# A change to a kernel

A Trainium2 kernel in raw Bass. Each change is traced through the code before it is run; then its result is given, and at the end why.

## The inputs

From the reference program:

~~~python
D_MODEL = 2048
BATCH = 1
SEQ = 128
DEPTH = 1
DEC_BATCH = 1
DEC_SEQ = 512
PAST_LEN = 128
GRID_W = 64
RW_HEADS = 16
RW_HEAD = 64
RW_DIM = RW_HEADS * RW_HEAD
DECAY_LORA = 64
AAA_LORA = 64
GATE_LORA = 128
RW_LN_EPS = 64e-5
HG_HEADS = 8
HG_DK = 128
HG_DV = 128
HG_KDIM = HG_HEADS * HG_DK
HG_VDIM = HG_HEADS * HG_DV
HG_CHUNK = 32
N_EXPERTS = 16
EXPERT_FF = 1024
CAPACITY_FACTOR = 2
NORM_EPS = 1e-6
N_MOD = 6
RW_COLS = 3 * RW_DIM + 2 * DECAY_LORA + 2 * AAA_LORA + GATE_LORA
HG_COLS = 3 * HG_KDIM + 2 * HG_VDIM
GATE_COLS = 2 * D_MODEL
IN_COLS = RW_COLS + HG_COLS + GATE_COLS
kernel_name = 'hybrid_rwkv7_hgrn2_ecmoe_diffusion_step'
_drawn_inputs = setup_inputs
def setup_inputs(seed: int = 0) -> dict:
    key = jax.random.key(seed)
    ks = iter(jax.random.split(key, 32))
    nrm = lambda shape, scale: jax.random.normal(next(ks), shape, jnp.float32) * scale
    uni = lambda shape, lo, hi: jax.random.uniform(next(ks), shape, jnp.float32, lo, hi)
    D = D_MODEL
    return {
        'x_prompt': nrm((BATCH, SEQ, D), 1.0),
        'x_sample': nrm((DEC_BATCH, DEC_SEQ, D), 1.0),
        'c': nrm((DEC_BATCH, D), 1.0),
        'state_rwkv': nrm((DEC_BATCH, DEPTH, 2, RW_HEADS, RW_HEAD, RW_HEAD), 0.5),
        'state_hgrn': nrm((DEC_BATCH, DEPTH, 2, HG_HEADS, HG_DK, HG_DV), 0.5),
        'c_ctx': nrm((D,), 1.0),
        'norm1_g': 1.0 + nrm((DEPTH, D), 0.02),
        'norm2_g': 1.0 + nrm((DEPTH, D), 0.02),
        'final_norm_g': 1.0 + nrm((D,), 0.02),
        'ada_w': nrm((DEPTH, D, N_MOD * D), D ** -0.5),
        'ada_b': nrm((DEPTH, N_MOD * D), 0.02),
        'w_in': nrm((DEPTH, D, IN_COLS), D ** -0.5),
        'rw_mu': uni((DEPTH, 2, RW_COLS), 0.0, 0.5),
        'rw_w0': uni((DEPTH, 2, RW_DIM), -5.0, 1.0),
        'rw_w2': nrm((DEPTH, 2, DECAY_LORA, RW_DIM), 0.5 * DECAY_LORA ** -0.5),
        'rw_a0': nrm((DEPTH, 2, RW_DIM), 0.5),
        'rw_a2': nrm((DEPTH, 2, AAA_LORA, RW_DIM), 0.5 * AAA_LORA ** -0.5),
        'rw_g2': nrm((DEPTH, GATE_LORA, RW_DIM), GATE_LORA ** -0.5),
        'rw_k_k': 0.85 + nrm((DEPTH, RW_DIM), 0.05),
        'rw_k_a': 1.0 + nrm((DEPTH, RW_DIM), 0.05),
        'rw_r_k': nrm((DEPTH, RW_HEADS, RW_HEAD), 0.1),
        'rw_ln_w': 1.0 + nrm((DEPTH, RW_DIM), 0.05),
        'rw_ln_b': nrm((DEPTH, RW_DIM), 0.02),
        'hg_lb': nrm((DEPTH + 1, 2, HG_KDIM), 1.0),
        'hg_norm_g': 1.0 + nrm((DEPTH, HG_VDIM), 0.02),
        'w_br_rwkv': nrm((DEPTH, RW_DIM, D), RW_DIM ** -0.5),
        'w_br_hgrn': nrm((DEPTH, HG_VDIM, D), HG_VDIM ** -0.5),
        'w_out': nrm((DEPTH, D, D), D ** -0.5),
        'moe_router': nrm((DEPTH, D, N_EXPERTS), D ** -0.5),
        'moe_w_gate': nrm((DEPTH, N_EXPERTS, D, EXPERT_FF), D ** -0.5),
        'moe_w_up': nrm((DEPTH, N_EXPERTS, D, EXPERT_FF), D ** -0.5),
        'moe_w_down': nrm((DEPTH, N_EXPERTS, EXPERT_FF, D), EXPERT_FF ** -0.5),
    }
def setup_inputs(seed=0):
    import zlib
    import numpy as np
    out = dict(_drawn_inputs(seed))
    spreads = {}
    factors = {'state_rwkv': 16.63,
     'state_hgrn': 8.0,
     'norm1_g': 2.673,
     'norm2_g': 3.02,
     'final_norm_g': 8.193,
     'rw_ln_w': 3.312,
     'rw_ln_b': 17.669,
     'hg_norm_g': 5.307}
    for name, (base, spread) in spreads.items():
        noise = np.random.default_rng([zlib.crc32(name.encode()), seed]).standard_normal(out[name].shape)
        drawn = base * np.exp(spread * noise) if base else spread * noise
        out[name] = jnp.asarray(drawn.astype(out[name].dtype))
    for name, factor in factors.items():
        out[name] = (out[name] * factor).astype(out[name].dtype)
    return out
~~~

## The kernel

This version passes the check below. Parts that the changes do not touch are left out, as marked.

~~~python
from contextlib import ExitStack, contextmanager
import math
import concourse.bass as bass
from concourse import mybir
P = 128
D = 2048
KT = D // P
NS, NP = 512, 128
T = NS + NP
TT = T // P
GRID_W = 64
RW_HEADS, RW_DIM = 16, 1024
PAIRS = RW_HEADS // 2
L = 64
NCH = T // L
BL = L // 2
HG_HEADS = 8
# ... lines 18 to 22 left out
CAP_S, CAP_P = 2 * NS // NE, 2 * NP // NE
# ... lines 24 to 37 left out
    before = nc.snapshot_sems()
# ... lines 39 to 46 left out
def stage_modulation(nc, I, S):
    with ExitStack() as ctx:
        sb = lambda name, shape, dt=F32: ctx.enter_context(nc.sbuf_tensor(name, shape, dt))
        sg = lambda name: nc.alloc_semaphore("ad_" + name)
        RING, KH, BANKS = 4, KT // 2, 3
# ... lines 52 to 61 left out
        ps = ctx.enter_context(nc.psum_tensor("psA", [P, 8, 512], F32))
# ... lines 63 to 68 left out
        block = ctx.enter_context(nc.Block())
        @block.sync
        def _(sp):
# ... lines 72 to 104 left out
            for i in range(3):
                c = 3 * RW_DIM + i * P
                sp.dma_start(S["slots"][i][:, :, :], I["w_in"][0].rearrange("(k p) n -> p k n", p=P)[:, :, c:c + P])\
                    .then_inc(S["wlora_in"], 16)
        @block.gpsimd
        def _(pool):
# ... lines 111 to 132 left out
            pool.sem_inc(s_const, 1)
# ... lines 134 to 199 left out
        def _(dve):
# ... lines 201 to 219 left out
            for i in range(4):
# ... lines 221 to 227 left out
                dve.sem_inc(s_modT, 1)
                link(nc.vector.scalar_tensor_tensor(out=A1[:, js, :], in0=modT[:, KT + 4 * i:KT + 4 * i + 4, :], scalar=1.0,
                                                    in1=bcast(ptab[:, 2, G1 + 4 * i:G1 + 4 * i + 4], 2, 2), op0=ALU.add, op1=ALU.mult))
                for j in range(4 * i, 4 * i + 4):
                    dve.wait_ge(s_xT, j + 1)
                    b = 4 + 2 * (j % 2)
                    nc.vector.tensor_scalar(S["hT"][:, j, 0:NS], ps[:, b, :], A1[:, j, 0:1], modT[:, j, 0:1],
                                            ALU.mult, ALU.add).then_inc(s_h, 1)
                    nc.vector.tensor_scalar(S["hT"][:, j, NS:T], ps[:, b + 1, 0:NP], A1[:, j, 1:2], modT[:, j, 1:2],
# ... lines 237 to 239 left out
HALF = T // 2
# ... lines 241 to 280 left out
def mix_neighbours(nc, link, out, raw, c, mu0, mu1):
    link(nc.vector.tensor_scalar(out, raw, c, None, ALU.mult))
    for cut, w in ((slice(0, NS), GRID_W), (slice(NS, T), NP)):
# ... lines 284 to 294 left out
def stage_lora(nc, I, S):
    with ExitStack() as ctx:
        sb = lambda name, shape, dt=F32: ctx.enter_context(nc.sbuf_tensor(name, shape, dt))
        sg = lambda name: nc.alloc_semaphore(name)
        w = S["slots"]
        raw = S["raw"]
        cl = sb("clora", [P, 3])
        ps = ctx.enter_context(nc.psum_tensor("psL", [P, 8, 512], F32))
        s_p, s_raw, s_v, s_mix, s_th = map(sg, (
            "lora_projected", "lora_raw", "lora_vec", "lora_mixed", "lora_tanh"))
        block = ctx.enter_context(nc.Block())
# ... lines 306 to 332 left out
        def _(dve):
# ... lines 334 to 345 left out
            dve.sem_inc(s_mix, 1)
            dve.wait_ge(s_th, 2)
            link(nc.vector.tensor_scalar(lora[:, 2, :], lora[:, 2, :], 0.5, 0.5, ALU.mult, ALU.add))
def stage_rwkv(nc, I, O, S):
    with ExitStack() as ctx:
        sb = lambda name, shape, dt=F32: ctx.enter_context(nc.sbuf_tensor(name, shape, dt))
# ... lines 352 to 357 left out
        SLOTS = 3
        w = S["slots"]
        raw, mix = S["raw"], sb("mix", [P, 3, T])
        kk, kds, ysum, outr = (sb(n, [P, T]) for n in ("kk", "kds", "ysum", "outr"))
        t1, t2, t3, t4, t5 = (sb(f"t{i}", [P, T]) for i in range(1, 6))
        lor = sb("lorasum", [P, 2, 2, T])
        gate = [sb(f"gate{i}", [P, T]) for i in range(2)]
# ... lines 365 to 382 left out
        ps = ctx.enter_context(nc.psum_tensor("psR", [P, 8, 512], F32))
        block = ctx.enter_context(nc.Block())
# ... lines 385 to 398 left out
        def tile_source(n):
            if n < 3:
                return n * RW_DIM
            r, i = divmod(n - 3, 7)
            if i < 4:
                return GATE0 + (4 * r + i) * P
            return HG0 + (i - 4) * HG_DIM if r == PAIRS - 1 else (i - 4) * RW_DIM + (r + 1) * P
        TILES = 3 + 7 * PAIRS
# ... lines 407 to 418 left out
        def _(sp):
            win = I["w_in"][0].rearrange("(k p) n -> p k n", p=P)
            for n in range(3, TILES):
                sp.wait_ge(sem("tile_done"), n - SLOTS + 1)
                c = tile_source(n)
                sp.dma_start(w[n % SLOTS][:, :, :], win[:, :, c:c + P]).then_inc(S["rw_in"][n % SLOTS], 16)
                if n >= 8 and (n - 8) % 7 == 0 and (n - 8) // 7 + 1 < PAIRS:
# ... lines 426 to 430 left out
            for i in (2, 0, 1):
                n = TILES + (i - TILES) % SLOTS
                sp.wait_ge(sem("tile_done"), n - SLOTS + 1)
# ... lines 434 to 436 left out
        def _(pool):
            for r in range(PAIRS):
# ... lines 439 to 466 left out
            for i in range(2):
                pool.wait_ge(sem(f"gate_out{i}"), 16 * 2 * PAIRS)
            pool.wait_ge(sem("final_out"), 32 * PAIRS)
            pool.wait_ge(sem("outr_out"), 16 * PAIRS)
        @block.tensor
        def _(pe):
            W = lambda name, n: pe.wait_ge(sem(name), n)
            done = [0]
            def fill(count):
                for p in range(done[0], min(done[0] + count, TILES * TILE)):
                    n, i = divmod(p, TILE)
                    h, k = divmod(i, KT)
                    if i == 0:
                        pe.wait_ge(S["rw_in"][n % SLOTS], 16 * (n // SLOTS + 1))
                        if n >= 2:
                            W("tile_taken", n - 1)
                    mm = nc.tensor.matmul(ps[:, 2 * (n % 2) + h, 0:HALF], w[n % SLOTS][:, k, :], S["hT"][:, k, h * HALF:(h + 1) * HALF],
# ... lines 484 to 487 left out
            def sums(lhsT, rhs, b):
# ... lines 489 to 542 left out
            def inverse(r):
# ... lines 544 to 550 left out
                for i in range(LEV):
                    for d in both:
                        for k, (c0, n) in enumerate(HALVES):
# ... lines 554 to 558 left out
                            for c in range(c0, c0 + n):
                                o = cols(4 + q % 4, n, 3 * BL)[:, c - c0, :]
                                if i == 0:
# ... lines 562 to 565 left out
                                    continue
# ... lines 567 to 599 left out
            def through_inverse(r):
# ... lines 601 to 605 left out
                W("tile_taken", min(first_gate(r) + 5, TILES))
# ... lines 607 to 658 left out
            for r in range(PAIRS):
# ... lines 660 to 675 left out
                sums(blockones, t3[:, :], 4).then_inc(sem("kk_sums"), 1)
# ... lines 677 to 696 left out
                sums(blockones, t1[:, :], 4).then_inc(sem("bonus_sums"), 1)
                sums(blockones, ysum[:, :], 6).then_inc(sem("mean_sums"), 1)
                fill(8)
                W("bonus_ready", r + 1)
                sums(g2[r % 2][:, 2, :], lora[:, 2, :], 4).then_inc(sem("gate_sums"), 1)
                W("y_centred", r + 1)
                W("y_squares", r + 1)
                sums(blockones, t2[:, :], 6).then_inc(sem("var_sums"), 1)
                fill(first_gate(r + 1) * TILE - done[0])
        @block.scalar
        def _(act):
# ... lines 708 to 722 left out
            for r in range(PAIRS):
# ... lines 724 to 733 left out
                A(Vn[0][:, :, :].rearrange("p c l -> p (c l)"), ps[:, 6:8, :].rearrange("p a n -> p (a n)")[:, 0:T], ACT.Copy).then_inc(sem("v_taken"), 1)
# ... lines 735 to 784 left out
                A(ysum[:, :], ps[:, 6:8, :].rearrange("p a n -> p (a n)")[:, 0:T], ACT.Copy).then_inc(sem("y_taken"), 1)
# ... lines 786 to 792 left out
        def _(dve):
# ... lines 794 to 803 left out
            for r in range(PAIRS):
                link(V.tensor_copy(pp[:, :], S["ptab"][:, 1, 0:120].rearrange("p (n e) -> p n e", e=PAIRS)[:, :, r]))
# ... lines 806 to 810 left out
                for i in range(3):
                    W("tile_taken", i + 1 if r == 0 else first_gate(r) - 3 + i + 1)
                    mix_neighbours(nc, link, mix[:, i, :], raw[:, i, :], dp[:, i:i + 1], pp[:, i:i + 1], pp[:, 3 + i:4 + i])
                    dve.sem_inc(sem("mixed"), 1)
# ... lines 815 to 848 left out
                dve.sem_inc(sem("raw_free"), 1)
# ... lines 850 to 913 left out
                for d in both:
# ... lines 915 to 919 left out
                    dve.sem_inc(sem("final_taken"), 1)
# ... lines 921 to 931 left out
                W("gate_sums", r + 1)
                if r:
                    W("outr_out", 16 * r)
                did(V.tensor_tensor(as_halves(outr[:, :]), as_halves(t4[:, :]), half_view(ps, 4), ALU.mult), "round_done", r + 1)
HLEV = (1, 2, 4, 8, 16, 32, 64)
HKINDS = 5
HB = 32
def stage_hgrn(nc, I, O, S):
    with ExitStack() as ctx:
        sb = lambda name, shape, dt=F32: ctx.enter_context(nc.sbuf_tensor(name, shape, dt))
        C = S["consts"]
        sems = {}
        def sem(name):
            if name not in sems:
                sems[name] = nc.alloc_semaphore("hg_" + name)
            return sems[name]
        w = S["slots"] + [sb(f"whg{i}", [P, KT, P]) for i in range(3, HKINDS)]
        halfraw = sb("halfraw", [P, 3, T])
        th = sb("hth", [P, 4, T])
        vT, gh = halfraw[:, 1, :], halfraw[:, 2, :]
        q, sgate = sb("hq", [P, T]), sb("sgate", [P, T])
        both = range(2)
        key, incl, excl = ([sb(f"{n}{d}", [P, T]) for d in both] for n in ("key", "incl", "excl"))
        qs, ks = ([sb(f"{n}{d}", [P, T]) for d in both] for n in ("qs", "ks"))
        att = sb("att", [P, TT, P])
        near = sb("attnear", [P, TT, HB])
        kn = [sb(f"kn{d}", [P, TT, P]) for d in both]
        vn = sb("vn", [P, TT, P])
        st = [sb(f"hst{d}", [P, TT - 1, P]) for d in both]
        fin = sb("hfin", [P, 2, P])
        o1, rt, osq = (S["raw"][:, i, :] for i in range(3))
        HAVE = 3
        w_in = S["hg_in"] + [sem(f"w_in{i}") for i in range(3, HKINDS)]
        lbp = sb("lbp", [P, 3, 16])
        NL = len(HLEV)
        NEAR = 1 + sum(1 for m in HLEV if 2 * m <= HB)
# ... lines 968 to 974 stand in the diff
        TILES = HG_HEADS * HKINDS
        def tok(b, c):
            return ps[:, b + c // 4, (c % 4) * P:(c % 4 + 1) * P]
        def seg(ap, m, half):
            return ap.rearrange("p (j a r) -> p j a r", a=2, r=m)[:, :, half, :]
        grams = lambda r, g: (NL + 1) * r + g + 1
        gram_bank = lambda g: 6 - 2 * (g % 2)
        def blocks_of(g):
            m = HLEV[g - 1] if g else 1
            if 2 * m <= HB:
                return HB, [(s, s) for s in quarter]
            w = m
            parts = [slice(w * i, w * i + w) for i in range(P // w)]
            return w, [(s, parts[i ^ 1]) for i, s in enumerate(parts)]
        @block.sync
        def _(sp):
            win = I["w_in"][0].rearrange("(k p) n -> p k n", p=P)
            s0 = lambda d: I["state_hgrn"][0, 0, d].rearrange("h k v -> (h k) v")
            s1 = lambda d: O["new_state_hgrn"][0, 0, d].rearrange("h k v -> (h k) v")
            def load(n):
                r, i = divmod(n, HKINDS)
                if r:
                    sp.wait_ge(sem("projected"), n - HKINDS + 1)
                c = HG0 + i * HG_DIM + r * P
                sp.dma_start(w[i][:, :, :], win[:, :, c:c + P]).then_inc(w_in[i], 16)
            for n in range(3, HKINDS):
                load(n)
            sp.dma_start(S["br"][:, 0], S["outr"].rearrange("n p t -> p n t")).then_inc(S["outr_in"], 16)
            for n in range(HKINDS + HAVE, 2 * HKINDS):
                load(n)
            for r in range(HG_HEADS):
                ahead = r + 2 < HG_HEADS
                if r:
                    sp.wait_ge(sem("states_used"), r)
                for d, c in ((0, 0), (1, TT - 2)):
                    sp.dma_start(st[d][:, c, :], s0(d)[r * P:(r + 1) * P, :]).then_inc(sem("s0_in"), 16)
# ... lines 1011 to 1018 left out
                if r == HG_HEADS - 2:
                    sp.wait_ge(sem("projected"), TILES)
                    merge_weights(sp, I, S, 0)
                    merge_weights(sp, I, S, 1)
            sp.wait_ge(sem("fin_out"), 32 * HG_HEADS)
        @block.gpsimd
        def _(pool):
# ... lines 1026 to 1030 left out
            link(nc.gpsimd.memset(hm[:, :, :], 0.0))
            link(nc.gpsimd.tensor_copy(hm[:, 0, :], C["ident"][:, :]))
            for l, m in enumerate(HLEV[:NEAR - 1]):
                nj = P // (2 * m)
                for d in both:
                    v = seg(hm[:, 1 + l, :], m, 1 - d)
                    link(nc.gpsimd.memset(v, 1.0))
                    link(nc.gpsimd.affine_select(out=v, in_=v, compare_op=ALU.is_ge, fill=0.0, base=-m * d,
                                                 pattern=[[-2 * m, nj], [0, m]], channel_multiplier=1))
                    link(nc.gpsimd.affine_select(out=v, in_=v, compare_op=ALU.is_ge, fill=0.0, base=m - 1 + m * d,
                                                 pattern=[[2 * m, nj], [0, m]], channel_multiplier=-1))
            for s in quarter:
                link(nc.gpsimd.tensor_copy(hn[s, :, :], hm[s, :, s]))
            pool.sem_inc(sem("masks_made"), 1)
            for r in range(HG_HEADS):
                pool.wait_ge(sem("att_taken"), (NL + 1) * r + NEAR)
                if r:
                    pool.wait_ge(sem("o_sums"), r)
                for s in quarter:
                    nc.gpsimd.tensor_copy(att[s, :, s], near[s, :, :]).then_inc(sem("near_placed"), 1)
        @block.tensor
        def _(pe):
            W = lambda name, n: pe.wait_ge(sem(name), n)
            ident = C["ident"][:, :]
            done = [HAVE * TILE]
            def fill(count):
                for p in range(done[0], min(done[0] + count, TILES * TILE)):
                    n, k2 = divmod(p, TILE)
                    h, k = divmod(k2, KT)
                    r, i = divmod(n, HKINDS)
                    b = 2 * (n % 2)
                    if k2 == 0:
                        pe.wait_ge(w_in[i], 16 * (r if i < HAVE else r + 1))
                        if n >= 2:
                            W("raw_taken", n - 1)
                    mm = nc.tensor.matmul(ps[:, b + h, 0:HALF], w[i][:, k, :], S["hT"][:, k, h * HALF:(h + 1) * HALF],
                                          start=(k == 0), stop=(k == KT - 1))
# ... lines 1068 to 1073 stand in the diff
                    for s, t in pairs:
                        mm = nc.tensor.matmul(ps[s, gram_bank(g), c * w:(c + 1) * w], k[:, c * P + s.start:c * P + s.stop],
                                              q[:, c * P + t.start:c * P + t.stop], start=True, stop=True)
                return mm
            pe.sem_inc(sem("projected"), HAVE)
            fill((HKINDS - HAVE) * TILE)
            for r in range(HG_HEADS):
                W("raw_taken", HKINDS * r + 4)
                if r:
                    W("o_scaled", r)
                for c in range(TT):
                    mm = nc.tensor.transpose(tok(4, c), vT[:, c * P:(c + 1) * P], ident)
                mm.then_inc(sem("v_turned"), 1)
                fill(18)
                W("diag_ready", r + 1)
                gram(0, qs[1], q).then_inc(sem("grams"), 1)
                W("vn_ready", r + 1)
                for l in range(NL):
                    W("scaled", 4 * (NL * r + l + 1))
                    if l:
# ... lines 1094 to 1099 stand in the diff
                        W("att_taken", (NL + 1) * (r + 1))
                    for c in range(TT):
                        mm = nc.tensor.transpose(tok(4 + 2 * d, c), ks[d][:, c * P:(c + 1) * P], ident)
                    mm.then_inc(sem("k_turned"), 1)
                fill(8)
                for d in both:
                    W("kn_ready", 2 * r + d + 1)
                    for c in range(TT):
# ... lines 1108 to 1113 stand in the diff
                    mm = nc.tensor.matmul(tok(4, c), vn[:, c, :], att[:, c, :], start=True, stop=(c == TT - 1))
                    if c < TT - 1:
                        for d in both:
# ... lines 1117 to 1122 stand in the diff
                mm.then_inc(sem("norm_sums"), 1)
                fill(min((r + 2) * HKINDS * TILE, TILES * TILE) - done[0])
        @block.scalar
        def _(act):
            W = lambda name, n: act.wait_ge(sem(name), n)
            A = nc.scalar.activation
            W("lb_diff", 1)
            A(lbp[:, 0, :], lbp[:, 0, :], ACT.Tanh, scale=0.5).then_inc(sem("lb_tanh"), 1)
            def take_raw(r, kinds):
                for i in kinds:
                    n = HKINDS * r + i
                    if n >= HAVE:
                        W("projected", n + 1)
                    if r:
                        W("raw_free", r)
                    src = half_view(ps, 2 * (n % 2)) if n >= HAVE else as_halves(S["raw"][:, i, :])
                    raw = {0: (0, 0.5), 3: (1, 1.0), 4: (2, 0.5)}.get(i)
                    tan = {0: 0, 1: 1, 2: 2, 4: 3}.get(i)
                    if tan is not None:
                        t = A(as_halves(th[:, tan, :]), src, ACT.Tanh, scale=0.5)
                    if raw is not None:
                        t = A(as_halves(halfraw[:, raw[0], :]), src, ACT.Copy, scale=raw[1])
                    t.then_inc(sem("raw_taken"), 1)
            take_raw(0, range(HKINDS))
            for r in range(HG_HEADS):
                last = r == HG_HEADS - 1
                W("v_turned", r + 1)
                A(vn[:, :, :].rearrange("p a b -> p (a b)"), wide(4), ACT.Copy).then_inc(sem("vn_ready"), 1)
                if not last:
                    take_raw(r + 1, range(3))
                for d in both:
                    W("k_turned", 2 * r + d + 1)
                    A(kn[d][:, :, :].rearrange("p a b -> p (a b)"), wide(4 + 2 * d), ACT.Copy).then_inc(sem("kn_ready"), 1)
                if not last:
                    take_raw(r + 1, (3,))
                W("o_sums", r + 1)
                A(osq[:, :], wide(4), ACT.Square).then_inc(sem("o_squares"), 1)
# ... lines 1160 to 1164 left out
        def _(dve):
# ... lines 1166 to 1184 left out
            for r in range(HG_HEADS):
                W("raw_taken", HKINDS * (r + 1))
# ... lines 1187 to 1200 left out
                dve.sem_inc(sem("raw_free"), 1)
# ... lines 1202 to 1208 left out
                def grow(l):
                    m = HLEV[l]
                    wide_t = lambda a: a.broadcast_to([P, T // (2 * m), m])
# ... lines 1212 to 1220 left out
                def take(g):
                    W("grams", grams(r, g))
                    w, pairs = blocks_of(g)
                    sums = ps[:, gram_bank(g), 0:TT * w].rearrange("p (c t) -> p c t", t=w)
                    if g < NEAR:
                        did(V.copy_predicated(near[:, :, :], i32(bcast(hn[:, g, :], TT, 1)), sums), "att_taken", grams(r, g))
                        return
                    for s, t in pairs:
                        ins = V.tensor_copy(att[s, :, t], sums[s])
                    did(ins, "att_taken", grams(r, g))
                scale(0)
                W("scaled", 4 * NL * r + 4)
                grow(0)
                if r:
                    W("near_placed", 4 * r)
                take(0)
                for l in range(NL):
                    if l + 1 < NL:
                        scale(l + 1)
                        W("scaled", 4 * (NL * r + l + 2))
                        grow(l + 1)
                    take(l + 1)
                for d in both:
                    V.tensor_tensor(ks[d][:, :], key[d][:, :], excl[d][:, :], ALU.mult).then_inc(sem("state_factors"), 1)
                    V.tensor_tensor(qs[d][:, :], q[:, :], incl[d][:, :], ALU.mult).then_inc(sem("state_factors"), 1)
                W("state_factors", 4 * (r + 1))
                W("s0_in", 32 * (r + 1))
                if r:
                    W("fin_out", 32 * r)
                for d in both:
                    W("kv_sums", 2 * r + d + 1)
                    did(V.tensor_copy(fin[:, d, :], tok(4 + 2 * d, TT - 1)), "fin_ready", 2 * r + d + 1)
                for j in range(TT - 2):
                    for d in both:
                        c, c2 = (j, j + 1) if d == 0 else (TT - 2 - j, TT - 3 - j)
                        e = c * P + (P - 1 if d == 0 else 0)
                        step(V.scalar_tensor_tensor(out=st[d][:, c2, :], in0=st[d][:, c, :], scalar=incl[d][:, e:e + 1],
                                                    in1=tok(4 + 2 * d, c), op0=ALU.mult, op1=ALU.add))
                    W("vector_line", line[0])
                dve.sem_inc(sem("states_ready"), 1)
                W("norm_root", r + 1)
                dve.sem_inc(sem("states_used"), 1)
                link(V.reciprocal(rt[:, :], rt[:, :]))
                did(V.tensor_tensor(o1[:, :], wide(4), rt[:, :], ALU.mult), "o_scaled", r + 1)
                did(V.scalar_tensor_tensor(out=S["br"][:, 1, r, :], in0=o1[:, :], scalar=S["ptab"][:, 2, HGN + r:HGN + r + 1], in1=sgate[:, :],
                                           op0=ALU.mult, op1=ALU.mult), "round_done", r + 1)
def merge_weights(sp, I, S, j):
# ... lines 1268 to 1273 stand in the diff
        sg = lambda name: ctx.enter_context(nc.semaphore("mg_" + name))
        SLOTS, RING, KQ = 2, 5, 4
        w, br = S["slots"], S["br"]
        th = [sb(f"gth{s}", [P, 2, T]) for s in range(SLOTS)]
        m1, m2 = (S["slots"][2][:, 5 * i:5 * i + 5, :].rearrange("p k n -> p (k n)") for i in range(2))
        spare = S["spare"]
        part = [spare[:, 512 * i:512 * i + 512] for i in range(2)]
        piece = [S["hT"][:, :, :].rearrange("p k t -> p (k t)")[:, i * 2048:(i + 1) * 2048].rearrange("p (k n) -> p k n", k=KQ)
                 for i in range(RING)]
        wideb = [spare[:, 1024:1536], S["slots"][2][:, 10:14, :].rearrange("p k n -> p (k n)")]
        GATES = {0: ("g1b", 0), 1: ("g1b", 1), 2: ("g1b", 2), 3: ("g1b", 3), 12: ("g2b", 0), 13: ("g2b", 1), 14: ("g2b", 2), 15: ("g2b", 3)}
# ... lines 1285 to 1291 stand in the diff
        s_wide = [sg(f"bias_in{i}") for i in range(2)]
# ... lines 1293 to 1306 stand in the diff
                for g in range(2):
                    sp.dma_start(th[j % SLOTS][:, g, :], S["gates"][j + g * KT]).then_inc(s_th[j % SLOTS], 16)
                c = 8 + j
                if j in GATES:
                    n = wides(j) - 1
                    if n >= 2:
                        sp.wait_ge(s_modT, folds([i for i in GATES if wides(i) == n - 1][0]))
                    sp.dma_start(wideb[n % 2][:, :], I["ada_b"][0, c * 512:(c + 1) * 512].partition_broadcast(P)).then_inc(s_wide[n % 2], 16)
                for q in range(KQ):
                    n = KQ * j + q
                    if n >= RING:
                        sp.wait_ge(s_used, n - RING + 1)
                    sp.dma_start(piece[n % RING], ada[:, q * KQ:(q + 1) * KQ, c * 512:(c + 1) * 512]).then_inc(s_ada[n % RING], 16)
        @block.tensor
        def _(pe):
            def fold(j, s=0):
                pe.wait_ge(s_part, j + 1)
                if j or s:
                    pe.wait_ge(s_modT, (folds(j - 1) if j else 0) + s)
                if j in GATES:
                    mm = nc.tensor.matmul(ps[:, 7, :], S["pickb"][:, s, :], part[j % 2][:, :], start=True, stop=True)
                else:
                    for c in range(4):
                        mm = nc.tensor.matmul(ps[:, 7, 2 * c:2 * c + 2], part[j % 2][:, c * P:(c + 1) * P], pick[:, :], start=True, stop=True)
                mm.then_inc(s_mod, 1)
            for j in range(KT):
                pe.wait_ge(s_w[j % SLOTS], 32 * (j // SLOTS + 1))
# ... lines 1334 to 1341 stand in the diff
                        mm = nc.tensor.matmul(PROMPT(j, g), lhsT, br[:, g, k, NS:T], start=(k == 0), stop=(k == PAIRS - 1))
                    mm.then_inc(s_branch, 1)
                if j:
                    fold(j - 1)
                for q in range(KQ):
                    n = KQ * j + q
                    pe.wait_ge(s_ada[n % RING], 16 * (n // RING + 1))
                    for t in range(4):
                        mm = nc.tensor.matmul(ps[32 * t:32 * t + 32, 6, :], cond[:, KQ * q + t, :], piece[n % RING][:, t, :],
                                              start=(q == 0), stop=(q == KQ - 1))
                    mm.then_inc(s_used, 1)
                if j - 1 in GATES:
                    fold(j - 1, 1)
            fold(KT - 1)
            fold(KT - 1, 1)
        @block.scalar
        def _(act):
            for j in range(KT):
                act.wait_ge(s_used, KQ * (j + 1))
                if j >= 2:
                    act.wait_ge(s_mod, folds(j - 2))
                nc.scalar.activation(part[j % 2][:, :], ps[:, 6, :], ACT.Copy).then_inc(s_part, 1)
        @block.vector
        def _(dve):
            def mod(j):
                c = 2 * KT + 4 * j
                if j in GATES:
                    name, i = GATES[j]
                    n = wides(j) - 1
                    dve.wait_ge(s_wide[n % 2], 16 * (n // 2 + 1))
                    for s in range(2):
                        dve.wait_ge(s_mod, (folds(j - 1) if j else 0) + s + 1)
                        nc.vector.scalar_tensor_tensor(out=S[name][:, s, i * 512:(i + 1) * 512], in0=wideb[n % 2][:, :], scalar=0.5,
                                                       in1=ps[:, 7, :], op0=ALU.mult, op1=ALU.add).then_inc(s_modT, 1)
                    return
                dve.wait_ge(s_mod, folds(j))
                nc.vector.tensor_tensor(modT[:, c:c + 4, :], ps[:, 7, 0:8].rearrange("p (n s) -> p n s", s=2),
                                        bcast(ptab[:, 0, c:c + 4], 2, 2), ALU.add).then_inc(s_modT, 1)
            for j in range(KT):
                s = j % SLOTS
                dve.wait_ge(s_th[s], 32 * (j // SLOTS + 1))
# ... lines 1383 to 1393 stand in the diff
                nc.vector.tensor_tensor(S["mergedT"][:, j, NS:T], th[s][:, 0, NS:T], th[s][:, 1, NS:T], ALU.add).then_inc(s_mix, 1)
                if j:
                    mod(j - 1)
            mod(KT - 1)
            dve.wait_ge(s_modT, folds(KT - 1))
            nc.vector.scalar_tensor_tensor(out=S["A2"][:, :, :], in0=modT[:, 4 * KT:5 * KT, :], scalar=1.0,
                                           in1=bcast(ptab[:, 2, G2:G2 + KT], 2, 2), op0=ALU.add, op1=ALU.mult).then_inc(s_A2, 1)
            dve.wait_ge(s_mix, KT)
            dve.wait_ge(s_A2, 1)
def stage_out_norm(nc, I, S):
    with ExitStack() as ctx:
        sb = lambda name, shape, dt=F32: ctx.enter_context(nc.sbuf_tensor(name, shape, dt))
        sg = lambda name: ctx.enter_context(nc.semaphore("on_" + name))
        RING, NG = 8, 4
        w = [S["slots"][i // 2][:, 8 * (i % 2):8 * (i % 2) + 8, :].rearrange("p k n -> p (k n)").rearrange("p (k n) -> p k n", k=2)
             for i in range(6)] + [sb(f"wout{i}", [P, 2, 512]) for i in range(6, RING)]
        rows = S["br"].rearrange("p g r t -> p (g r t)").rearrange("p (t n) -> p t n", t=TT)
        spare = S["spare"]
        prod = [spare[:, 512 * i:512 * i + 512] for i in range(2)]
        wr, part = sb("wr", [P, KT, 32]), sb("rpart", [P, P])
        diag, junk = sb("diag", [P, P]), spare[:, 1024:1536]
        ssq, var, root, rstd = sb("ssq2", [P, TT, NG]), sb("var2", [P, TT]), sb("root2", [P, TT]), sb("rstd2", [P, TT])
        mx, sm, ex = sb("mx", [P, TT]), sb("sm", [P, TT]), sb("ex", [P, TT, NE])
        ps = ctx.enter_context(nc.psum_tensor("psO", [P, 8, 512], F32))
        s_w = [sg(f"w_in{s}") for s in range(RING)]
        s_acc = [sg(f"x1_stored{t}") for t in range(TT)]
        (s_x, s_r, s_z, s_used, s_o, s_p, s_x1, s_q, s_v, s_root, s_rstd, s_diag, s_ht, s_h2a, s_h2d, s_rt, s_rc, s_lg, s_lr, s_ex,
         s_hn, s_hrow) = map(sg, (
            "x_in", "router_in", "router_zeroed", "w_used", "out_sums", "products", "x1_ready", "squares", "vector_line", "root", "rstd",
            "diagonal", "h2_turned", "h2_act", "h2_vec", "router_sums", "router_copied", "logits", "logits_ready", "exps",
            "h2_normed", "h2_stored"))
        block = ctx.enter_context(nc.Block())
        mT, g1b, A2, modT = S["mergedT"], S["g1b"], S["A2"], S["modT"]
        h2T = S["hT"]
        LAST = NG - 1
        bank = lambda n, t: (5 * n + t) % 8 if n < LAST else (7, 0)[t % 2]
# ... lines 1430 to 1433 left out
        def _(sp):
            wo = I["w_out"][0].rearrange("(k p) n -> p k n", p=P)
            def weights(i):
                n, k = divmod(i, KT // 2)
# ... lines 1438 to 1467 left out
        def _(pe):
# ... lines 1469 to 1499 left out
            for n in range(LAST):
# ... lines 1501 to 1514 left out
                pe.sem_inc(s_used, 1)
# ... lines 1516 to 1639 left out
def expert_ring(S):
    flat = lambda t: t.rearrange("p k n -> p (k n)")
    br = S["br"].rearrange("p g r t -> p (g r t)")
    many = [flat(S["mergedT"][:, :, :]), flat(S["hT"][:, :, :]), br]
    five = lambda t: [t[:, i * 2048:(i + 1) * 2048] for i in range(5)]
    return five(many[0]) + [flat(t[:, :, :]) for t in S["slots"][:1]] + five(many[1]) + five(many[2])
# ... lines 1646 to 1654 left out
def stage_experts(nc, I, S):
    with ExitStack() as ctx:
        sb = lambda name, shape, dt=F32: ctx.enter_context(nc.sbuf_tensor(name, shape, dt))
        sg = lambda name: ctx.enter_context(nc.semaphore("ex_" + name))
# ... lines 1659 to 1668 left out
        RING = len(ring)
        xr = [sb(f"xr{i}", [P, D]) for i in range(2)]
        xg = [sb(f"xg{i}", [P, KT, M]) for i in range(2)]
        yrow = [S["spare"], S["slots"][2][:, :, :].rearrange("p k n -> p (k n)")]
        room = S["slots"][1][:, :, :].rearrange("p k n -> p (k n)")
# ... lines 1674 to 1681 left out
        ps = ctx.enter_context(nc.psum_tensor("psE", [P, 8, 512], F32))
# ... lines 1683 to 1690 left out
        block = ctx.enter_context(nc.Block())
# ... lines 1692 to 1737 left out
        def _(pe):
            ident = S["consts"]["ident"]
            T = nc.tensor.transpose
# ... lines 1741 to 1747 left out
            def columns(e, b):
# ... lines 1749 to 1752 left out
                for k in range(n):
                    mm = T(ps[:, XBANK[b], k * M:(k + 1) * M], xr[e % 2][0:M, (k0 + k) * P:(k0 + k + 1) * P], ident[0:M, 0:M])
                mm.then_inc(s_xT, 1)
            def gate_up(e):
                if e:
                    pe.wait_ge(s_hid, e)
                for what in gu(e):
# ... lines 1760 to 1775 left out
                    if k == KT // KC - 1 and g == 1:
                        mm.then_inc(s_gus, 1)
                        pe.wait_ge(s_gus, e + 1)
                        pe.sem_inc(free, 1)
                    else:
                        mm.then_inc(free, 1)
            def turn(e):
# ... lines 1783 to 1785 left out
                for m in range(FT // 4):
                    mm = T(ps[:, 7, m * P:(m + 1) * P], hidp[:, m * P:(m + 1) * P], ident[:, :])
                mm.then_inc(s_ht, 1)
                for m in range(FT // 2):
                    mm = T(ps[:, 6, m * P:(m + 1) * P], hid[:, m * P:(m + 1) * P], ident[:, :])
                mm.then_inc(s_ht, 1)
            def down(e):
# ... lines 1793 to 1795 left out
                for what in dn(e):
# ... lines 1797 to 1806 left out
                    if m == FT - 1:
                        mm.then_inc(s_down, 1)
                        pe.wait_ge(s_down, e + 1)
                        pe.sem_inc(free, 1)
                    else:
                        mm.then_inc(free, 1)
            for t in range(TT - 1):
                T(ps[0:NE, 0, t * P:(t + 1) * P], S["aff"][:, t, :], ident[:, :])
# ... lines 1815 to 1854 left out
        def _(dve):
# ... lines 1856 to 1902 left out
            link(V.tensor_copy(left[32:32 + NE, 0:NP], ps[32:32 + NE, 1, 0:NP]))
# ... lines 1904 to 1910 left out
            link(V.tensor_scalar(rankI[32:32 + NE, MS:M], rankI[32:32 + NE, MS:M], float(NS), None, ALU.add))
# ... lines 1912 to 1933 left out
def stage_final(nc, I, O, S):
    with ExitStack() as ctx:
        sb = lambda name, shape, dt=F32: ctx.enter_context(nc.sbuf_tensor(name, shape, dt))
        sg = lambda name: ctx.enter_context(nc.semaphore("fi_" + name))
# ... lines 1938 to 1942 left out
        block = ctx.enter_context(nc.Block())
# ... lines 1944 to 1967 left out
            dve.wait_ge(s_g, 16)
            for t in range(TT):
                dve.wait_ge(s_root, t + 1)
                V.reciprocal(rs[:, t:t + 1], root[:, t:t + 1]).then_inc(s_r, 1)
                dve.wait_ge(s_r, t + 1)
                dve.wait_ge(s_x[t], 16)
                V.scalar_tensor_tensor(out=y[:, t, :], in0=x[:, t, :], scalar=rs[:, t:t + 1], in1=g[:, :],
                                       op0=ALU.mult, op1=ALU.mult).then_inc(s_y, 1)
def build_layer(nc, I, O):
    with ExitStack() as ctx:
        sb = lambda name, shape, dt=F32: ctx.enter_context(nc.sbuf_tensor(name, shape, dt))
        S = {"consts": {"ident": sb("ident", [P, P]), "bd": sb("bdmask", [P, 1, 2, L]), "cm": sb("cmask", [P, 6, L]),
                        "ci": sb("cident", [P, L]), "ns": sb("nstart", [P, T]), "ones": sb("ones", [P, P]), "eps": sb("epsv", [P, 2])},
             "ptab": sb("ptab", [P, 3, P]), "modT": sb("modT", [P, 96, 2]),
             "cond": sb("cond", [P, KT, 32]), "pick": sb("pick", [P, 2]), "pickb": sb("pickb", [P, 2, P]),
             "pick16": sb("pick16", [P, NE]),
             "A1": sb("A1", [P, KT, 2]), "A2": sb("A2", [P, KT, 2]), "aff": sb("aff", [P, TT, NE]),
             "gates": nc.dram_tensor("gates_scratch", (2 * KT, P, T), F32, kind="Internal").ap(),
             "outr": nc.dram_tensor("outr_scratch", (PAIRS, P, T), F32, kind="Internal").ap(),
             "acc": nc.dram_tensor("acc_scratch", (T, D), F32, kind="Internal").ap(),
             "h2rows": nc.dram_tensor("h2_scratch", (T, D), F32, kind="Internal").ap(),
             }
        many = lambda name, n: [ctx.enter_context(nc.semaphore(f"{name}{i}")) for i in range(n)]
        S["wlora_in"], S["outr_in"] = ctx.enter_context(nc.semaphore("wlora_in")), ctx.enter_context(nc.semaphore("outr_in"))
        S["rw_in"], S["lw_in"], S["hg_in"], S["mg_in"], S["ex_in"] = (many(n, c) for n, c in (
            ("rw_tile_in", 3), ("lw_in", 2), ("hg_tile_in", 3), ("mg_tile_in", 2), ("ex_piece_in", EARLY)))
        with nc.sbuf_tensor("hT", [P, KT, T], F32) as hT, nc.sbuf_tensor("slot0", [P, KT, P], F32) as w0,\
                nc.sbuf_tensor("slot1", [P, KT, P], F32) as w1, nc.sbuf_tensor("slot2", [P, KT, P], F32) as w2,\
                nc.sbuf_tensor("spare", [P, D], F32) as spare:
            S["hT"], S["slots"], S["spare"] = hT, [w0, w1, w2], spare
            S["raw"] = spare[:, 0:3 * T].rearrange("p (a t) -> p a t", a=3)
            with nc.sbuf_tensor("lora", [P, 3, T], F32) as lora, nc.sbuf_tensor("lw", [P, 2, 3, P], F32) as lw:
                S["lora"], S["lw"] = lora, lw
                with cleared_semaphores(nc):
                    stage_modulation(nc, I, S)
                    stage_lora(nc, I, S)
# ... lines 2004 to 2009 stand in the diff
                    S["g2b"], S["mergedT"] = g2b, mergedT
# ... lines 2011 to 2016 stand in the diff
        return S
_INS = ["x_prompt", "x_sample", "c", "state_rwkv", "state_hgrn", "c_ctx", "norm1_g", "norm2_g", "final_norm_g",
        "ada_w", "ada_b", "w_in", "rw_mu", "rw_w0", "rw_w2", "rw_a0", "rw_a2", "rw_g2", "rw_k_k", "rw_k_a", "rw_r_k",
        "rw_ln_w", "rw_ln_b", "hg_lb", "hg_norm_g", "w_br_rwkv", "w_br_hgrn", "w_out", "moe_router",
        "moe_w_gate", "moe_w_up", "moe_w_down"]
_OUTS = [("y_prompt", (1, NP, D)), ("y_sample", (1, NS, D)), ("new_state_rwkv", (1, 1, 2, RW_HEADS, 64, 64)),
         ("new_state_hgrn", (1, 1, 2, HG_HEADS, P, P))]
def kernel(**inputs):
    import numpy as _np
    import concourse.bacc as _bacc
    from concourse.bass_utils import run_bass_kernel_spmd as _run
    nc = _bacc.Bacc("TRN2", target_bir_lowering=False, num_devices=1)
    arrays, I, O = {}, {}, {}
    for name in _INS:
        a = _np.ascontiguousarray(inputs[name])
        arrays[f"in_{name}"] = a
        I[name] = nc.dram_tensor(f"in_{name}", a.shape, F32, kind="ExternalInput").ap()
    for name, shape in _OUTS:
        O[name] = nc.dram_tensor(f"out_{name}", shape, F32, kind="ExternalOutput").ap()
    build_layer(nc, I, O)
    r = _run(nc, [arrays], core_ids=[0])
    return tuple(r.results[0][f"out_{name}"] for name, _ in _OUTS)
~~~

## The check

Each version is built for the chip and then run in the instruction-level simulator with its race detector on. The run must end, and the outputs must be finite and agree with the reference within bounds. A version can fail by a data race, a semaphore race, a deadlock, NaN or inf, wrong values, a read of memory that it has not written, or a refusal by the build. The simulator fills memory that was never written with NaN and refuses most reads of bytes that still belong to an earlier tile. The race detector takes semaphore waits and drains, with what follows from them, as order. Queue order serves between TensorE's matmuls and transposes, except in the row-tile case below; on another engine it does not order a compute instruction's write after an earlier compute instruction's read, whatever the distance. It also counts as data races, when nothing orders them, two engines on one PSUM bank and 32-partition quadrant, reads included; two matmuls from different row tiles of one tiling mode into one bank and quadrant; and two Pool instructions in which different Q7 cores both read or both write the same 16 partitions, the cores being counted from each operand's start partition. A wait on an engine's compute instruction covers its earlier compute instructions. Most reads of SBUF or PSUM bytes last written under another tensor's name are refused, padding included.

## Change 1, to the kernel above

~~~diff
--- before.py
+++ after.py
@@ -968,7 +968,7 @@
         hm = sb("hmask", [P, NEAR, P])
         hn = sb("hnear", [P, NEAR, HB])
         quarter = [slice(HB * i, HB * i + HB) for i in range(P // HB)]
-        ps = ctx.enter_context(nc.psum_tensor("psH", [P, 8, 512], F32))
+        ps = S["psB"]
         block = ctx.enter_context(nc.Block())
         wide = lambda b: ps[:, b:b + 2, :].rearrange("p a n -> p (a n)")[:, 0:T]
         TILE = 2 * KT
@@ -1068,6 +1068,19 @@
                     if k2 == TILE - 1:
                         mm.then_inc(sem("projected"), 1)
                     done[0] = p + 1
+            begun = [0]
+            def branch(count):
+                for p in range(begun[0], begun[0] + count):
+                    j, k = divmod(p, PAIRS)
+                    if p == 0:
+                        W("raw_taken", TILES)
+                        pe.wait_ge(S["outr_in"], 16)
+                    if k == 0:
+                        pe.wait_ge(S["mg_in"][j], 32)
+                    lhsT = S["slots"][j][:, k, :]
+                    nc.tensor.matmul(ps[:, j, :], lhsT, S["br"][:, 0, k, 0:NS], start=(k == 0), stop=(k == PAIRS - 1))
+                    nc.tensor.matmul(ps[:, 2 + j, 0:NP], lhsT, S["br"][:, 0, k, NS:T], start=(k == 0), stop=(k == PAIRS - 1))
+                    begun[0] = p + 1
             def gram(g, k, q):
                 w, pairs = blocks_of(g)
                 for c in range(TT):
@@ -1094,6 +1107,8 @@
                         W("att_taken", (NL + 1) * r + l)
                     gram(l + 1, ks[l % 2], qs[l % 2]).then_inc(sem("grams"), 1)
                     fill(14)
+                    if r == HG_HEADS - 1 and l:
+                        branch(2)
                 for d in both:
                     W("state_factors", 2 * (2 * r + d + 1))
                     if d == 0:
@@ -1108,6 +1123,8 @@
                         mm = nc.tensor.matmul(tok(4 + 2 * d, c), kn[d][:, c, :], vn[:, c, :], start=True, stop=True)
                     mm.then_inc(sem("kv_sums"), 1)
                 fill(8)
+                if r == HG_HEADS - 1:
+                    branch(2)
                 W("states_ready", r + 1)
                 W("near_placed", 4 * (r + 1))
                 for c in range(TT):
@@ -1117,6 +1134,8 @@
                             mm = nc.tensor.matmul(tok(4, c), st[d][:, c, :], qs[d][:, c * P:(c + 1) * P], start=False, stop=(d == 1))
                 mm.then_inc(sem("o_sums"), 1)
                 fill(8)
+                if r == HG_HEADS - 1:
+                    branch(AHEAD * PAIRS - begun[0])
                 W("o_squares", r + 1)
                 for h in range(2):
                     mm = nc.tensor.matmul(ps[:, 6 + h, 0:HALF], C["ones"][:, :], osq[:, h * HALF:(h + 1) * HALF], start=True, stop=True)
@@ -1268,6 +1287,7 @@
     for g, name in enumerate(("w_br_rwkv", "w_br_hgrn")):
         src = I[name][0].rearrange("(k p) n -> p k n", p=P)
         sp.dma_start(S["slots"][j % 2][:, PAIRS * g:PAIRS * (g + 1), :], src[:, :, j * P:(j + 1) * P]).then_inc(S["mg_in"][j % 2], 16)
+AHEAD = 2
 def stage_merge(nc, I, S):
     with ExitStack() as ctx:
         sb = lambda name, shape, dt=F32: ctx.enter_context(nc.sbuf_tensor(name, shape, dt))
@@ -1285,7 +1305,7 @@
         folds = lambda j: sum(2 if i in GATES else 1 for i in range(j + 1))
         wides = lambda j: sum(1 for i in range(j + 1) if i in GATES)
         cond, pick, ptab, modT = S["cond"], S["pick"], S["ptab"], S["modT"]
-        ps = ctx.enter_context(nc.psum_tensor("psM", [P, 8, 512], F32))
+        ps = S["psB"]
         s_w = S["mg_in"]
         s_th = [sg(f"tanh_in{s}") for s in range(SLOTS)]
         s_ada = [sg(f"ada_in{i}") for i in range(RING)]
@@ -1293,14 +1313,15 @@
         (s_branch, s_m, s_mix, s_used, s_part, s_mod, s_modT, s_A2) = map(sg, (
             "branch_sums", "products", "merged", "piece_used", "chunk_copied", "mod_sums", "mod_ready", "norm2_factor"))
         block = ctx.enter_context(nc.Block())
-        SAMPLE = lambda j, g: ps[:, 3 * (j % 2) + g, :]
-        PROMPT = lambda j, g: ps[:, 3 * (j % 2) + 2, g * NP:(g + 1) * NP]
+        branches = lambda j, g: 2 * j + g + 1 - min(j + 1, AHEAD)
+        SAMPLE = lambda j, g: ps[:, j % 2 + 4 * g, :]
+        PROMPT = lambda j, g: ps[:, 2 + j % 2, g * NP:(g + 1) * NP]
         @block.sync
         def _(sp):
             ada = I["ada_w"][0].rearrange("(k p) n -> p k n", p=P)
             for j in range(KT):
                 if j >= SLOTS:
-                    sp.wait_ge(s_branch, 2 * (j - SLOTS) + 2)
+                    sp.wait_ge(s_branch, branches(j - SLOTS, 1))
                     merge_weights(sp, I, S, j)
                 if j >= SLOTS:
                     sp.wait_ge(s_mix, j - SLOTS + 1)
@@ -1334,8 +1355,8 @@
                 if j >= 2:
                     pe.wait_ge(s_m, 3 * (j - 1))
                 for g in range(2):
-                    if j == 0:
-                        pe.wait_ge(S["outr_in"], 16)
+                    if j < AHEAD and g == 0:
+                        continue
                     for k in range(PAIRS):
                         lhsT = w[j % SLOTS][:, PAIRS * g + k, :]
                         nc.tensor.matmul(SAMPLE(j, g), lhsT, br[:, g, k, 0:NS], start=(k == 0), stop=(k == PAIRS - 1))
@@ -1383,11 +1404,12 @@
                 if j:
                     dve.wait_ge(s_mix, j)
                 for g, m in enumerate((m1, m2)):
-                    dve.wait_ge(s_branch, 2 * j + g + 1)
+                    if g or j >= AHEAD:
+                        dve.wait_ge(s_branch, branches(j, g))
                     nc.vector.scalar_tensor_tensor(out=m[:, 0:NS], in0=th[s][:, g, 0:NS], scalar=1.0, in1=SAMPLE(j, g),
                                                    op0=ALU.add, op1=ALU.mult).then_inc(s_m, 1)
                 nc.vector.scalar_tensor_tensor(out=th[s][:, :, NS:T], in0=th[s][:, :, NS:T], scalar=1.0,
-                                               in1=ps[:, 3 * (j % 2) + 2, 0:2 * NP].rearrange("p (g n) -> p g n", g=2),
+                                               in1=ps[:, 2 + j % 2, 0:2 * NP].rearrange("p (g n) -> p g n", g=2),
                                                op0=ALU.add, op1=ALU.mult).then_inc(s_m, 1)
                 dve.wait_ge(s_m, 3 * j + 3)
                 nc.vector.tensor_tensor(S["mergedT"][:, j, 0:NS], m1[:, 0:NS], m2[:, 0:NS], ALU.add)
@@ -2004,6 +2026,8 @@
                     stage_rwkv(nc, I, O, S)
             with nc.sbuf_tensor("branches", [P, 2, PAIRS, T], F32) as br:
                 S["br"] = br
+                sums = ExitStack()
+                S["psB"] = sums.enter_context(nc.psum_tensor("psB", [P, 8, 512], F32))
                 with cleared_semaphores(nc):
                     stage_hgrn(nc, I, O, S)
                 with nc.sbuf_tensor("g2b", [P, 2, D], F32) as g2b, nc.sbuf_tensor("mergedT", [P, KT, T], F32) as mergedT:
@@ -2011,6 +2035,7 @@
                     with nc.sbuf_tensor("g1b", [P, 2, D], F32) as g1b:
                         S["g1b"] = g1b
                         stage_merge(nc, I, S)
+                        sums.close()
                         stage_out_norm(nc, I, S)
                     stage_experts(nc, I, S)
         stage_final(nc, I, O, S)
~~~

### Trace

1. The hunks in order.
 - Line 968: `ps` in `stage_hgrn` becomes `S["psB"]` instead of its own `psH`.
 - Line 1068: a new `branch(count)` on TensorE. It waits `raw_taken`, `outr_in` and `mg_in[j]`, reads slots 0 and 1 and `br[:, 0]`, and writes banks j and 2+j.
 - Lines 1094, 1108, 1117: calls of `branch` in the last head round.
 - Line 1268: `AHEAD = 2`.
 - Lines 1285 and 1293: the merge takes `psB`; `branches`, `SAMPLE` and `PROMPT` get new counts and banks; the SP wait on `s_branch` is recounted.
 - Line 1334: g=0 is skipped for j<2 and the `outr_in` wait is removed.
 - Line 1383: the DVE wait is skipped for g=0, j<2, and the prompt read moves to bank 2+j%2.
 - Lines 2004 and 2011: `psB` is opened before `stage_hgrn` and closed before `stage_out_norm`.

2. Does `branch` cover its range once? It is called under `r == HG_HEADS - 1 and l`, so for l=1..6: 12 steps, p=0..11. After the state products `branch(2)` gives p=12,13. After `o_sums`, `branch(16 - 14)` gives p=14,15. `range` is built once per call, so updating `begun[0]` inside does not disturb it. p=0..7 is j=0, k=0..7; p=8..15 is j=1. Each group starts at k=0 and stops at k=7. `AHEAD` is a module name defined before any call. The outer `mm` is not touched, since `branch` binds none, and every `then_inc` is attached before the call or after a new `mm`. The groups are complete.

3. Are banks 0–3 free in round 7? `fill` writes `b = 2 * (n % 2)`, banks 0–3. At the end of round 6 its argument is `min(8*5*32, 40*32) - done[0]`, so done becomes 1280 and all `fill` calls in round 7 are empty. The remaining uses are `tok(4..)`, `gram_bank` 6 or 4, `wide(4)` and `6 + h`: banks 4–7. ACT reads banks 0–3 in `take_raw`, one `raw_taken` increment per tile, 40 in all. `W("raw_taken", TILES)` waits for 40 and covers ACT's earlier reads, the Tanh before a Copy included. DVE waits for `HKINDS * (r + 1)` = 40 at the top of round 7 before it makes the scaled factors, so 40 is reached before the PE gets to l=1. The line taking kind 4 is left out, but that DVE wait requires it. No bank collision and no stall here.

4. Do the open groups survive? Bank 0 (sample, 512 columns) and bank 2 (prompt, columns 0–127) are accumulated while `gram` and transposes work on banks 4–7. The Trainium skill's PSUM page limits what a starting matmul clears to the bank it writes, so the partial sums stay. In the merge `PROMPT(0,1)` starts in bank 2, columns 128–255: it clears bits over the bank, but the g=0 group is finished and data are kept. Columns 0–127 keep their sums for the DVE read.

5. Are the operands written before use? `merge_weights` for 0 and 1 is issued by SP at r=6 after `projected` 40, when no projection matmul reads slots 0 and 1 any longer. Each call gives two increments of 16 on `mg_in[j]`, so `wait_ge(S["mg_in"][j], 32)` needs both DMAs in full. `lhsT = S["slots"][j][:, k, :]` with k<8 is the `w_br_rwkv` half, as g=0 in the merge. `br[:, 0]` is loaded at the start of SP's program with 16 on `outr_in`, waited at p=0. DVE writes only `br[:, 1, r]`, disjoint bytes. Could the PE wait on SP while SP waits on the PE? SP's `projected` 40 is supplied by the end of PE round 6, before `branch`. SP's lines 1011–1018 are left out; the printed SP waits concern rounds already past. The cycle question closes for the printed lines.

6. The counts of `s_branch`. Increments are one each at (0,1), (1,1), (2,0), (2,1), and so on. `branches(0,1)` = 2−1 = 1; `branches(1,1)` = 4−2 = 2; `branches(2,0)` = 5−2 = 3; `branches(2,1)` = 4; `branches(15,1)` = 32−2 = 30, the total. SP at j=2 waits 1 before overwriting slot 0: that increment follows both the g=1 matmuls and, in PE order, the earlier g=0 ones. At j=3 it waits 2 for slot 1. The next `mg_in` increments therefore come after the PE's waits for 32, so no wait is met by other increments. In the merge `s_w` 32 at j=0 is already satisfied; `mg_in` comes from `build_layer`, entered before the snapshot that `cleared_semaphores` takes, though the body of that helper is partly left out. The passing merge needs the same value to survive.

7. Merge banks. `SAMPLE` uses 0, 1 for g=0 and 4, 5 for g=1; `PROMPT` uses 2, 3; the modulation sums use 6 and 7. All eight are distinct. For j=0 the DVE reads bank 0 with no `s_branch` wait while the PE writes 4, 2, then 5, 3. Bank 0 is next written at j=2, behind `pe.wait_ge(s_m, 3)`, which is all three DVE reads of j=0. Bank 2 is read only after the g=1 wait. For j=15, the write follows `s_m` 42, the reads through j=13. No same-bank pair is left unordered.

8. Is the unwaited DVE read of banks 0 and 1 ordered after the `branch` matmuls, which carry no increment? The PE later issues `norm_sums` with an increment; the chain to `norm_root`, partly in left-out ACT lines, leads to DVE's `W("norm_root", 8)` before the stage ends. A wait on an engine's compute instruction covers its earlier compute instructions. The block end stands between as well. That closes it by a chain, not by queue order.

9. What of bank 4, newly written at j=0 by the merge and last read by DVE in `o_scaled`? The PE has no wait on that final read inside `stage_hgrn`. The order is the end of the block and the semaphore clearing. The passing merge at once writes bank 0 and, through the ada pieces, bank 6, which `stage_hgrn` filled with norm sums that ACT reads; slot 2 is reused likewise. The boundary carries this order already, and the change leaves that boundary in place.

10. The removed `outr_in` wait: later merge reads of `br[:, 0]` for j≥2 are by the PE, which waited for 16 at p=0. Order holds.

11. Tensor names and space. The merge reads bytes written in `stage_hgrn`, under one name `psB`, so no foreign-name read. `psB` is 8 banks, all of PSUM: `psR` is gone when it opens, neither stage opens another PSUM tensor, and `sums.close()` precedes `psO`. It closes while `g1b`, opened later, is still live; that one is SBUF, a different memory, so PSUM is released in its own order. SBUF does not grow. The matmul shapes (128 by 128 stationary, 512 or 128 moving columns, one bank) are those of the merge.

12. Weighing: no fault was found. The riskiest access is the DVE's read of banks 0 and 1 without an `s_branch` wait. `W("norm_root", r + 1)` and the stage end close it on the writing side, and `pe.wait_ge(s_m, 3 * (j - 1))` on the reuse side. What remains is left-out lines and the builder's handling of the interleaved close. The forecast is a pass.

Verdict before the run: it passes the check (chance of passing: 90 in 100).

### Result

The version passed the check. It also gave the right result on a Trainium2 chip.

## Why change 1 passed

A near version failed with a semaphore race:

~~~text
SemaphoreRace: PE (I-25331) increments semaphore 127:mg_branch_sums from 2 to 3 and is not ordered after DVE (I-26273)'s wait for it >= 2, which can be met by PE (I-25309) (incremented it to 2) and also by this update: on hardware the wait may pass after either.
~~~

From that version to this one:

~~~diff
--- before.py
+++ after.py
@@ -1314,4 +1314,5 @@
             "branch_sums", "products", "merged", "piece_used", "chunk_copied", "mod_sums", "mod_ready", "norm2_factor"))
         block = ctx.enter_context(nc.Block())
+        branches = lambda j, g: 2 * j + g + 1 - min(j + 1, AHEAD)
         SAMPLE = lambda j, g: ps[:, j % 2 + 4 * g, :]
         PROMPT = lambda j, g: ps[:, 2 + j % 2, g * NP:(g + 1) * NP]
@@ -1321,5 +1322,5 @@
             for j in range(KT):
                 if j >= SLOTS:
-                    sp.wait_ge(s_branch, 2 * (j - SLOTS) + 2)
+                    sp.wait_ge(s_branch, branches(j - SLOTS, 1))
                     merge_weights(sp, I, S, j)
                 if j >= SLOTS:
@@ -1356,5 +1357,4 @@
                 for g in range(2):
                     if j < AHEAD and g == 0:
-                        pe.sem_inc(s_branch, 1)
                         continue
                     for k in range(PAIRS):
@@ -1405,5 +1405,6 @@
                     dve.wait_ge(s_mix, j)
                 for g, m in enumerate((m1, m2)):
-                    dve.wait_ge(s_branch, 2 * j + g + 1)
+                    if g or j >= AHEAD:
+                        dve.wait_ge(s_branch, branches(j, g))
                     nc.vector.scalar_tensor_tensor(out=m[:, 0:NS], in0=th[s][:, g, 0:NS], scalar=1.0, in1=SAMPLE(j, g),
                                                    op0=ALU.add, op1=ALU.mult).then_inc(s_m, 1)
~~~

The likeliest break is `s_branch`, because the merge now skips the g=0 sums for j=0 and j=1. In this version every increment hangs on a matmul, `mm.then_inc(s_branch, 1)`, and the skip is a bare `continue`. `branches(j, g)` recounts: (0,1) is 1, (1,1) is 2, (2,0) is 3, and (15,1) is 30.

The near version kept the old count with `pe.sem_inc(s_branch, 1)` before that `continue`. At j=0 this gives 1 and the g=1 matmul gives 2; at j=1 the bare increment gives 3. The message names that update, 2 to 3, and DVE's wait for >= 2, which is the j=0, g=1 wait. The PSUM page states the rule: a sequencer increment waits only for dispatch of earlier matmuls, so it can fire before they complete. No PE wait between the two depends on DVE, since `pe.wait_ge(s_m, 3 * (j - 1))` starts at j=2. DVE could then read bank 4 early.

The dropped DVE wait for g=0 is safe. The `branch` sums precede `norm_sums` on PE, matmuls complete in order, and DVE passes `W("norm_root", r + 1)` at 8 in the last round. ACT's lines in that chain are left out.

The trace in hindsight. The forecast was right. Steps 6 and 8 decided it: the counts of `s_branch` end at 30, and the unwaited reads of banks 0 and 1 follow `norm_root`. Step 6 does not ask whether each `s_branch` increment marks a matmul's completion, the point on which the near version failed; its "no wait is met by other increments" was argued for `mg_in` only. Steps 3, 5 and 8 lean partly on left-out lines. Step 9 leans on the block end and on what the passing kernel does. The result settles for this run the doubts about that boundary and about closing `psB` while `g1b` is open.

To carry over. When matmuls move out of a loop whose semaphore others count, recount the waits and leave increments on the matmuls; a bare TensorE `sem_inc` in place of a removed one can pass a wait before earlier matmuls complete, unless it is ordered after that wait or after the increments that the wait counts.
